# Gate-matrix DRAM layout, an on-chip first gate tile, earlier reload of stored tokens, and pool, memset and load order around the mixer and dense phases

A Trainium2 kernel in Tile, reviewed for correctness before it was run.

## The reference

~~~python
import math
import jax, jax.numpy as jnp
from jax import lax
import numpy as np
D_MODEL = 1024
BATCH = 1
SEQ = 1024
DEPTH = 1
N_META = 16
CHUNK = 128
ROPE_BASE = 10000.0
EPS = 1e-6
MLA_HEADS = 8
MLA_Q_LORA = 384
MLA_KV_LORA = 256
MLA_NOPE = 64
MLA_ROPE = 32
MLA_V = 64
MLA_QK = MLA_NOPE + MLA_ROPE
RET_HEADS = 8
RET_DK = 64
RET_DV = 128
PEER_HEADS = 8
PEER_NKEYS = 128
PEER_EXPERTS = PEER_NKEYS * PEER_NKEYS
PEER_DQ = 128
PEER_TOPK = 16
PEER_BLOCK = 256
IN_SIZES = (MLA_Q_LORA, MLA_KV_LORA, MLA_ROPE, RET_HEADS * RET_DK, RET_HEADS * RET_DK,
            RET_HEADS * RET_DV, RET_HEADS * RET_DV, D_MODEL, D_MODEL)
IN_WIDTH = sum(IN_SIZES)
kernel_name = "hybrid_mla_retention_peer_meta"
def rmsnorm(x, g):
    xf = x.astype(jnp.float32)
    y = xf * lax.rsqrt(jnp.mean(xf * xf, axis=-1, keepdims=True) + EPS)
    return (y * g.astype(jnp.float32)).astype(x.dtype)
def rope(x, pos):
    half = x.shape[-1] // 2
    inv = ROPE_BASE ** (-jnp.arange(half, dtype=jnp.float32) / half)
    ang = pos.astype(jnp.float32)[:, None] * inv[None, :]
    cos, sin = jnp.cos(ang), jnp.sin(ang)
    xf = x.astype(jnp.float32)
    x1, x2 = xf[..., :half], xf[..., half:]
    return jnp.concatenate([x1 * cos - x2 * sin, x1 * sin + x2 * cos], -1).astype(x.dtype)
def causal_block_attention(q, k, v):
    B, H, L, dqk = q.shape
    dv = v.shape[-1]
    nblk = -(-L // CHUNK)
    Lp = nblk * CHUNK
    qp = jnp.pad(q, ((0, 0), (0, 0), (0, Lp - L), (0, 0)))
    kpos = jnp.arange(L)
    scale = 1.0 / math.sqrt(dqk)
    def one_block(i):
        qb = lax.dynamic_slice_in_dim(qp, i * CHUNK, CHUNK, axis=2)
        s = jnp.einsum('bhqd,bhkd->bhqk', qb, k).astype(jnp.float32) * scale
        qpos = i * CHUNK + jnp.arange(CHUNK)
        s = jnp.where(kpos[None, :] <= qpos[:, None], s, -jnp.inf)
        p = jax.nn.softmax(s, axis=-1)
        return jnp.einsum('bhqk,bhkd->bhqd', p.astype(v.dtype), v)
    out = lax.map(one_block, jnp.arange(nblk))
    out = out.transpose(1, 2, 0, 3, 4).reshape(B, H, Lp, dv)
    return out[:, :, :L]
def mla_branch(c_q, c_kv, k_pe, pos, g_q_lora, w_uq, g_kv_lora, w_ukv, g_qk_q, g_qk_k):
    B, L, _ = c_q.shape
    q = (rmsnorm(c_q, g_q_lora) @ w_uq).reshape(B, L, MLA_HEADS, MLA_QK)
    kv = (rmsnorm(c_kv, g_kv_lora) @ w_ukv).reshape(B, L, MLA_HEADS, MLA_NOPE + MLA_V)
    k_nope, v = kv[..., :MLA_NOPE], kv[..., MLA_NOPE:]
    k = jnp.concatenate([k_nope, jnp.broadcast_to(k_pe[:, :, None, :], (B, L, MLA_HEADS, MLA_ROPE))], -1)
    q = rmsnorm(q, g_qk_q).transpose(0, 2, 1, 3)
    k = rmsnorm(k, g_qk_k).transpose(0, 2, 1, 3)
    q = jnp.concatenate([q[..., :MLA_NOPE], rope(q[..., MLA_NOPE:], pos)], -1)
    k = jnp.concatenate([k[..., :MLA_NOPE], rope(k[..., MLA_NOPE:], pos)], -1)
    o = causal_block_attention(q, k, v.transpose(0, 2, 1, 3))
    return o.transpose(0, 2, 1, 3).reshape(B, L, MLA_HEADS * MLA_V)
def retention_branch(q, k, v, gate, pos, g_gn):
    B, L, _ = q.shape
    H, C = RET_HEADS, CHUNK
    q = rope(q.reshape(B, L, H, RET_DK).transpose(0, 2, 1, 3), pos)
    k = rope(k.reshape(B, L, H, RET_DK).transpose(0, 2, 1, 3), pos) * (RET_DK ** -0.5)
    v = v.reshape(B, L, H, RET_DV).transpose(0, 2, 1, 3)
    P = (-N_META) % C
    Lp = L + P
    NC = Lp // C
    padf = lambda t: jnp.pad(t, ((0, 0), (0, 0), (P, 0), (0, 0))).reshape(B, H, NC, C, t.shape[-1])
    qc, kc, vc = padf(q), padf(k), padf(v)
    log_gamma = jnp.log(1.0 - 2.0 ** (-5.0 - jnp.arange(H, dtype=jnp.float32)))
    idx = jnp.arange(C, dtype=jnp.float32)
    diff = idx[:, None] - idx[None, :]
    decay = jnp.where(diff[None] >= 0, jnp.exp(jnp.maximum(diff, 0.0)[None] * log_gamma[:, None, None]), 0.0)
    zeta = jnp.exp((C - 1 - idx)[None, :] * log_gamma[:, None])
    xi = jnp.exp((idx + 1)[None, :] * log_gamma[:, None])
    gamma_c = jnp.exp(C * log_gamma)
    scores = jnp.einsum('bhncd,bhnmd->bhncm', qc, kc) * decay[None, :, None]
    inner = jnp.einsum('bhncm,bhnme->bhnce', scores, vc)
    chunk_kv = jnp.einsum('bhnmd,bhnme->bhnde', kc * zeta[None, :, None, :, None], vc)
    def step(state, kv_n):
        return gamma_c[None, :, None, None] * state + kv_n, state
    init = jnp.zeros((B, H, RET_DK, RET_DV), chunk_kv.dtype)
    _, prev_states = lax.scan(step, init, jnp.moveaxis(chunk_kv, 2, 0))
    prev_states = jnp.moveaxis(prev_states, 0, 2)
    cross = jnp.einsum('bhncd,bhnde->bhnce', qc, prev_states) * xi[None, :, None, :, None]
    y = (inner + cross).reshape(B, H, Lp, RET_DV)[:, :, P:]
    yf = y.astype(jnp.float32)
    mu = jnp.mean(yf, -1, keepdims=True)
    var = jnp.mean((yf - mu) ** 2, -1, keepdims=True)
    yn = ((yf - mu) * lax.rsqrt(var + EPS)).transpose(0, 2, 1, 3).reshape(B, L, H * RET_DV)
    yn = (yn * g_gn.astype(jnp.float32)).astype(gate.dtype)
    return jax.nn.silu(gate) * yn
def mixer_sublayer(h, pos, g_mix, w_in, g_q_lora, w_uq, g_kv_lora, w_ukv, g_qk_q, g_qk_k,
                   w_mla_out, g_ret_gn, w_ret_out, w_mix_out):
    hn = rmsnorm(h, g_mix)
    z = hn @ w_in
    c_q, c_kv, k_pe, r_q, r_k, r_v, r_g, za, zr = jnp.split(z, np.cumsum(IN_SIZES)[:-1].tolist(), axis=-1)
    y_a = mla_branch(c_q, c_kv, k_pe, pos, g_q_lora, w_uq, g_kv_lora, w_ukv, g_qk_q, g_qk_k) @ w_mla_out
    y_r = retention_branch(r_q, r_k, r_v, r_g, pos, g_ret_gn) @ w_ret_out
    merged = jax.nn.sigmoid(za) * y_a + jax.nn.sigmoid(zr) * y_r
    return merged @ w_mix_out
def peer_sublayer(h, g_ffn, w_peer_q, keys_1, keys_2, peer_u, peer_v):
    shape = h.shape
    x = rmsnorm(h, g_ffn).reshape(-1, shape[-1])
    T = x.shape[0]
    q = (x @ w_peer_q).reshape(T, PEER_HEADS, PEER_DQ)
    half = PEER_DQ // 2
    s1 = jnp.einsum('thd,kd->thk', q[..., :half], keys_1).astype(jnp.float32)
    s2 = jnp.einsum('thd,kd->thk', q[..., half:], keys_2).astype(jnp.float32)
    v1, i1 = lax.top_k(s1, PEER_TOPK)
    v2, i2 = lax.top_k(s2, PEER_TOPK)
    cand = (v1[..., :, None] + v2[..., None, :]).reshape(T, PEER_HEADS, PEER_TOPK * PEER_TOPK)
    sc, ci = lax.top_k(cand, PEER_TOPK)
    e1 = jnp.take_along_axis(i1, ci // PEER_TOPK, axis=-1)
    e2 = jnp.take_along_axis(i2, ci % PEER_TOPK, axis=-1)
    eidx = (e1 * PEER_NKEYS + e2).reshape(T, PEER_HEADS * PEER_TOPK)
    gates = jax.nn.softmax(sc, axis=-1).reshape(T, PEER_HEADS * PEER_TOPK).astype(x.dtype)
    pad = (-T) % PEER_BLOCK
    nb = (T + pad) // PEER_BLOCK
    xb = jnp.pad(x, ((0, pad), (0, 0))).reshape(nb, PEER_BLOCK, -1)
    ib = jnp.pad(eidx, ((0, pad), (0, 0))).reshape(nb, PEER_BLOCK, -1)
    gb = jnp.pad(gates, ((0, pad), (0, 0))).reshape(nb, PEER_BLOCK, -1)
    def block(args):
        xt, it, gt = args
        act = jax.nn.gelu(jnp.einsum('td,tkd->tk', xt, peer_u[it]), approximate=False)
        return jnp.einsum('tk,tkd->td', gt * act, peer_v[it])
    y = lax.map(block, (xb, ib, gb)).reshape(nb * PEER_BLOCK, -1)[:T]
    return y.reshape(shape)
def setup_inputs(seed: int = 0) -> dict:
    key = jax.random.key(seed)
    ks = jax.random.split(key, 20)
    f32 = jnp.float32
    nrm = lambda k, s, sc: jax.random.normal(k, s, f32) * sc
    gain = lambda k, s: 1.0 + 0.02 * jax.random.normal(k, s, f32)
    return {
        "x": nrm(ks[0], (BATCH, SEQ, D_MODEL), 1.0),
        "meta_tokens": nrm(ks[1], (N_META, D_MODEL), 1.0),
        "g_mix": gain(ks[2], (DEPTH, D_MODEL)),
        "w_in": nrm(ks[3], (DEPTH, D_MODEL, IN_WIDTH), D_MODEL ** -0.5),
        "g_q_lora": gain(ks[4], (DEPTH, MLA_Q_LORA)),
        "w_uq": nrm(ks[5], (DEPTH, MLA_Q_LORA, MLA_HEADS * MLA_QK), MLA_Q_LORA ** -0.5),
        "g_kv_lora": gain(ks[6], (DEPTH, MLA_KV_LORA)),
        "w_ukv": nrm(ks[7], (DEPTH, MLA_KV_LORA, MLA_HEADS * (MLA_NOPE + MLA_V)), MLA_KV_LORA ** -0.5),
        "g_qk_q": gain(ks[8], (DEPTH, MLA_QK)),
        "g_qk_k": gain(ks[9], (DEPTH, MLA_QK)),
        "w_mla_out": nrm(ks[10], (DEPTH, MLA_HEADS * MLA_V, D_MODEL), (MLA_HEADS * MLA_V) ** -0.5),
        "g_ret_gn": gain(ks[11], (DEPTH, RET_HEADS * RET_DV)),
        "w_ret_out": nrm(ks[12], (DEPTH, RET_HEADS * RET_DV, D_MODEL), (RET_HEADS * RET_DV) ** -0.5),
        "w_mix_out": nrm(ks[13], (DEPTH, D_MODEL, D_MODEL), D_MODEL ** -0.5),
        "g_ffn": gain(ks[14], (DEPTH, D_MODEL)),
        "w_peer_q": nrm(ks[15], (DEPTH, D_MODEL, PEER_HEADS * PEER_DQ), D_MODEL ** -0.5),
        "peer_keys_1": nrm(ks[16], (DEPTH, PEER_NKEYS, PEER_DQ // 2), (PEER_DQ // 2) ** -0.5),
        "peer_keys_2": nrm(ks[17], (DEPTH, PEER_NKEYS, PEER_DQ // 2), (PEER_DQ // 2) ** -0.5),
        "peer_u": nrm(ks[18], (DEPTH, PEER_EXPERTS, D_MODEL), D_MODEL ** -0.5),
        "peer_v": nrm(ks[19], (DEPTH, PEER_EXPERTS, D_MODEL), PEER_HEADS ** -0.5),
    }
def reference(x, meta_tokens, g_mix, w_in, g_q_lora, w_uq, g_kv_lora, w_ukv, g_qk_q, g_qk_k,
              w_mla_out, g_ret_gn, w_ret_out, w_mix_out, g_ffn, w_peer_q, peer_keys_1,
              peer_keys_2, peer_u, peer_v):
    B = x.shape[0]
    meta = jnp.broadcast_to(meta_tokens.astype(x.dtype)[None], (B, N_META, x.shape[-1]))
    h = jnp.concatenate([meta, x], axis=1)
    pos = jnp.arange(h.shape[1])
    for layer in range(DEPTH):
        h = h + mixer_sublayer(h, pos, g_mix[layer], w_in[layer], g_q_lora[layer], w_uq[layer],
                               g_kv_lora[layer], w_ukv[layer], g_qk_q[layer], g_qk_k[layer],
                               w_mla_out[layer], g_ret_gn[layer], w_ret_out[layer], w_mix_out[layer])
        if layer == DEPTH - 1:
            h = h[:, N_META:]
        h = h + peer_sublayer(h, g_ffn[layer], w_peer_q[layer], peer_keys_1[layer], peer_keys_2[layer],
                              peer_u[layer], peer_v[layer])
    return h
_drawn_inputs = setup_inputs
def setup_inputs(seed=0):
    import zlib
    import numpy as np
    out = dict(_drawn_inputs(seed))
    spreads = {}
    factors = {'g_q_lora': 8.0,
     'g_kv_lora': 7.407,
     'g_qk_q': 8.0,
     'g_qk_k': 7.883,
     'g_ret_gn': 28.704,
     'g_ffn': 8.0}
    for name, (base, spread) in spreads.items():
        noise = np.random.default_rng([zlib.crc32(name.encode()), seed]).standard_normal(out[name].shape)
        drawn = base * np.exp(spread * noise) if base else spread * noise
        out[name] = __import__('jax').numpy.asarray(drawn.astype(out[name].dtype))
    for name, factor in factors.items():
        out[name] = (out[name] * factor).astype(out[name].dtype)
    return out
~~~

## The kernel before

This version passed the check below.

Parts that the change does not touch are left out, as marked.

~~~python
from collections import deque
from contextlib import ExitStack
from itertools import chain
import numpy as np
import concourse.bass as bass
import concourse.tile as tile
from concourse import mybir
from concourse._compat import with_exitstack
F32 = mybir.dt.float32
BF16 = mybir.dt.bfloat16
F32R = mybir.dt.float32r
I32 = mybir.dt.int32
U32 = mybir.dt.uint32
AF = mybir.ActivationFunctionType
OP = mybir.AluOpType
AX = mybir.AxisListType
PSUM = bass.MemoryType.PSUM
DRAM = bass.MemoryType.DRAM
P = 128
D = 1024
KD = 8
NMETA = 16
NBLK = 8
GROUPS = ((0, 1, 2), (3, 4), (5, 6, 7))
NGROUP = 1
NGATH = sum(len(g) for g in GROUPS[:NGROUP])
ND = NBLK - NGATH
DT = ND * P
TW = 512
EPS = 1e-6
H = 8
NEG = -1.0e30
NCAND = 80
TS = 32
GE = 8
CB = 8
GLB = 4
AHEAD = 48
RING = 3
ROWS = 5
SPLIT = 3
GTB = 2
DELAY = 8.0
STEPS = (((86, 72), (116, 64), (116, 144)), ((112, 90), (112, 90), (112,)), (80, 50))
HEAD = 20
BUBBLE = 12
LEAVE = ((6, 6, 3), (0, 1, 1))
RATES = ((0.0, 0.0), (0.5, 0.2), (0.3, 0.3), (0.8, 0.2), (0.9, 0.45), (0.0, 0.52))
def shape_constants():
    f = np.float32
    pos = np.arange(NMETA + 1024).astype(f)
    def angles(half):
        inv = np.power(f(10000.0), -np.arange(half, dtype=f) / f(half)).astype(f)
        a = (pos[:, None] * inv[None, :]).astype(f).astype(np.float64)
        return np.cos(a), np.sin(a)
    c, s = angles(16)
    rt = np.zeros((NBLK + 1, P, 2, 2, 16), f)
    full = np.stack([np.stack([c, c], 1), np.stack([-s, s], 1)], 1).astype(f)
    rt[:NBLK] = full[NMETA:].reshape(NBLK, P, 2, 2, 16)
    rt[NBLK, :NMETA] = full[:NMETA]
    rope_mla = rt.reshape(NBLK + 1, P, 64)
    c, s = angles(32)
    mid = 520.0
    ret = np.zeros((4, NBLK + 1, P, 2, 4, 32), f)
    for hp in range(4):
        for seg in range(4):
            h = 2 * hp + seg % 2
            lg = np.log(1.0 - 2.0 ** (-5.0 - h))
            w = np.exp((pos.astype(np.float64) - mid) * lg) if seg < 2 else \
                np.exp(-(pos.astype(np.float64) - mid) * lg) / 8.0
            tab = np.stack([c * w[:, None], s * w[:, None]], 1).astype(f)
            ret[hp, :NBLK, :, :, seg] = tab[NMETA:].reshape(NBLK, P, 2, 32)
            ret[hp, NBLK, :NMETA, :, seg] = tab[:NMETA]
# ... lines 74 to 125 left out
def hybrid_layer(ctx: ExitStack, tc: tile.TileContext, out, a, dbg=None):
    nc = tc.nc
    V, S, T, G = nc.vector, nc.scalar, nc.tensor, nc.gpsimd
    dbg = dbg or {}
    const = ctx.enter_context(tc.tile_pool(name="const", bufs=1))
    work = ctx.enter_context(tc.tile_pool(name="work", bufs=2))
    wp = ctx.enter_context(tc.tile_pool(name="wp", bufs=2))
    ps = ctx.enter_context(tc.tile_pool(name="ps", bufs=2, space=PSUM))
    dram = ctx.enter_context(tc.tile_pool(name="dram", bufs=1, space=DRAM))
    mixers = ExitStack()
    mw = mixers.enter_context(tc.tile_pool(name="mw", bufs=2))
    gat = ctx.enter_context(tc.tile_pool(name="gat", bufs=1, side="right"))
# ... lines 138 to 140 left out
    def pace(cost):
# ... lines 142 to 144 left out
        for k, queue in enumerate(background):
            credit[k] += cost * pacing["rates"][k]
            while queue and credit[k] > 0:
                c = next(queue[0], None)
                if c is None:
                    queue.popleft()
                else:
                    credit[k] -= c
            if not queue:
                credit[k] = 0.0
        pacing["busy"] = False
    def finish(k, leave=0):
        pacing["busy"] = True
        while len(background[k]) > leave:
            for _ in background[k].popleft():
                pass
        pacing["busy"] = False
    def load_const(name, ap, shape):
        t = const.tile(shape, F32, name=name)
        nc.sync.dma_start(t, ap)
        return t
    def bcast(ap, n, off=0):
        return bass.AP(tensor=ap.tensor, offset=ap.offset + off, ap=[[0, P], [1, n]])
    kT_d = dram.tile([H, 96, NMETA + 1024], F32, name="kT_d")
    qT_d = dram.tile([H, 96, 1024], F32, name="qT_d")
    v_d = dram.tile([NBLK + 1, P, 512], F32, name="v_d")
    xn_d = dram.tile([NGATH, P, D], F32, name="xn_d")
    h2_d = dram.tile([NBLK, P, D], F32, name="h2_d")
    xT_d = [[dram.tile([P, KD, P * len(blocks)], F32, name=f"xT_{n}{g}") for n in ("hi", "lo")]
            for g, blocks in enumerate(GROUPS[NGROUP:-1])]
    gate_d = dram.tile([DT // TS, P, P * TS], F32, name="gate_d")
    gl_d = dram.tile([AHEAD, P, DT], F32, name="gl_d")
    mhalf = const.tile([P, 16], F32, name="mhalf")
    V.memset(mhalf, -0.5)
    def rsqrt(v, n, name, bufs=2):
        y = work.tile([P, n], F32, name=name, bufs=bufs)
        G.tensor_tensor(y, v, mhalf[:, 0:n], OP.pow)
        return y
    def split(hi, lo, src):
        S.activation(hi, src, AF.Copy)
        V.tensor_tensor(lo, src, hi.bitcast(F32), OP.subtract)
    def split_piece(m, load):
        raw = wp.tile([P, 1024], F32, name="raw", bufs=RING)
        load(raw[:, :m])
        hi = wp.tile([P, 1024], F32R, name="whi", bufs=SPLIT)
        lo = wp.tile([P, 1024], F32R, name="wlo", bufs=SPLIT)
        split(hi[:, :m], lo[:, :m], raw[:, :m])
        pace(pacing["piece"])
        return hi, lo
    def split_pieces(ap, k, width):
        per = max(1, 1024 // width)
        for j0 in range(0, k, per):
            n = min(per, k - j0)
            hi, lo = split_piece(n * width, lambda r: nc.sync.dma_start(
                r.rearrange("p (j c) -> p j c", j=n), ap[:, j0:j0 + n, :]))
            for j in range(n):
                c = slice(j * width, (j + 1) * width)
                yield hi[:, c], lo[:, c]
    def load_split(*args):
        return list(split_pieces(*args))
    def mm3(o, st, mv, first, last):
        T.matmul(o, st[0], mv[0], start=first, stop=False)
        T.matmul(o, st[0], mv[1], start=False, stop=False)
        T.matmul(o, st[1], mv[0], start=False, stop=last)
    def square_sum(src, acc):
        junk = mw.tile([P, TW], F32, name="zt").bitcast(BF16)
        S.activation(junk[:, :src.shape[-1]], src, AF.Square, accum_out=acc)
    def norm_scale(tiles, name):
        n = len(tiles)
        ss = work.tile([P, n], F32, name=f"ss_{name}")
        v = work.tile([P, n], F32, name=f"v_{name}")
        for k in (slice(0, 1), slice(1, n)):
            for i in range(n)[k]:
                square_sum(tiles[i], ss[:, i:i + 1])
            if range(n)[k]:
                V.tensor_scalar(v[:, k], ss[:, k], 1.0 / D, EPS, op0=OP.mult, op1=OP.add)
                r = rsqrt(v[:, k], len(range(n)[k]), f"r_{name}{k.start}")
                for i in range(n)[k]:
                    yield i, r[:, i - k.start:i - k.start + 1]
    def transposed(dst, src, i):
        for j0 in range(0, KD, 4):
            pt = tr()
# ... lines 227 to 232 left out
    def zacc(name="zacc"):
        return ps.tile([P, 2, 512], F32, name=name, tag="zacc", bufs=3)
    def tr():
        return ps.tile([P, TW], F32, name="tr", bufs=2)
    def interleave(parts, counts, until=None):
        done = [0] * len(parts)
        live = set(range(len(parts)))
# ... lines 240 to 255 left out
    def open_pool(name, side="left"):
        st = ExitStack()
        return st, st.enter_context(tc.tile_pool(name=name, bufs=1, side=side, reuse_waits="tile"))
    class Group:
        pass
    def group(g):
        blocks = GROUPS[g]
        nbk = len(blocks)
        W = P * nbk
# ... lines 265 to 268 left out
        own = Group()
        def pool(name, side="left"):
            return open_pool(f"{name}{g}", side)
        def start(phase):
            pacing["piece"] = 5.2 * nbk / 4
            pacing["rates"] = RATES[phase]
        def open_inputs():
            own.gps, gp = pool("gp", "right" if own.right else "left")
            own.hn = [gp.tile([P, KD, P * nb], F32R, name=n) for n in ("hn_hi", "hn_lo")]
        def znat(ap, width, lhs, n):
            z = zacc().rearrange("p a (b c) -> p (a b) c", b=2)
            for j, w in enumerate(split_pieces(ap, KD, width)):
# ... lines 281 to 285 left out
        def latents():
# ... lines 287 to 289 left out
            for b in every:
                xt = npool.tile([P, D], F32, name="xt", bufs=nb)
# ... lines 292 to 297 left out
            g_mix = npool.tile([P, D], F32, name="g_mix")
# ... lines 299 to 314 left out
            def squares(z, n):
                sq = pp.tile([P, TW], F32, name="sqT", bufs=3)
                S.activation(sq[:, :n * P], z, AF.Square)
                return sq
            def mean_square(sqs, n, name):
# ... lines 320 to 323 left out
                v = work.tile([P, n], F32, name=name)
                V.tensor_scalar(v, pt[:, 0:n], 1.0 / (P * len(sqs)), EPS, op0=OP.mult, op1=OP.add)
                return v
            def latent_T(c, z, n, gcol, dst):
                for j, w in enumerate(split_pieces(a["w_lat"][c], KD, P)):
                    mm3(z, w, [t[:, j, :n * P] for t in hn], j == 0, j == KD - 1)
# ... lines 330 to 334 left out
            ckvT = [pl.tile([P, 2, P * nb], F32R, name=f"ckvT_{n}") for n in ("hi", "lo")]
            cqT = [pl.tile([P, 3, W], F32R, name=f"cqT_{n}") for n in ("hi", "lo")]
            kpe = pl.tile([P, nb, 32], F32, name="kpe")
# ... lines 338 to 346 left out
            kpT = pp.tile([P, TW], F32, name="sqT", bufs=3)
            S.activation(kpT[0:32, :P * nb], pz[0:32, 1, :P * nb], AF.Copy)
            yield
            ss_pe = work.tile([P, nb], F32, name="ss_pe")
# ... lines 351 to 365 left out
            r_kv2 = work.tile([P, nb], F32, name="r_kv2")
            V.scalar_tensor_tensor(r_kv2, r_kv, 1.0 / 96, r_kv, op0=OP.mult, op1=OP.mult)
            m_pe = work.tile([P, nb], F32, name="m_pe")
            V.tensor_scalar(m_pe, ss_pe, 1.0 / 96, EPS, op0=OP.mult, op1=OP.add)
            rt = pl.tile([P, nb, 2, 2, 16], F32, name="rt")
            for i, b in enumerate(every):
                nc.sync.dma_start(rt[:, i].rearrange("p a b c -> p (a b c)"), a["c_rope_mla"][b])
            def g_tables(gr, name, n):
                tg = pl.tile([P, n, 2, 2, 16], F32, name=name)
# ... lines 375 to 382 left out
            kroped = pl.tile([P, nb, 2, 16], F32, name="kroped")
            ktmp = pl.tile([P, nb, 2, 16], F32, name="ktmp")
# ... lines 385 to 390 left out
            def head_tiles(n):
                sq = pp.tile([P, 576], F32, name="sq")
                nat = pp.tile([P, 768], F32, name="nat", bufs=2)
                return sq[:, :n], nat
            def to_heads(nat, store, scale):
                m, nh = nat.shape[1], nat.shape[2]
                per = 4 // m
                st = pp.tile([P, 1024], F32, name="headT", bufs=1)
# ... lines 399 to 410 left out
            def key_unit(c, i0, m, w):
# ... lines 412 to 419 left out
                def rest():
# ... lines 421 to 423 left out
                    ss = work.tile([P, m, 4], F32, name="ssh")
# ... lines 425 to 428 left out
                    rn = work.tile([P, m, 4], F32, name="rn")
# ... lines 430 to 434 left out
                    vn = pp.tile([P, 2, 4, 64], F32, name="vn")
# ... lines 436 to 448 left out
            def query_unit(c, w):
# ... lines 450 to 455 left out
                def rest():
# ... lines 457 to 459 left out
                    ss = work.tile([P, nbk, 2], F32, name="ssh")
# ... lines 461 to 480 left out
            units += [(("w_uq", c, 3, 192), query_unit, (c,)) for c in range(4)]
            held, before = {}, None
            def hold(k):
                if k < len(units) and units[k][0] not in held:
                    name, c, n, width = units[k][0]
                    held.clear()
                    held[units[k][0]] = load_split(a[name][c], n, width)
                return held[units[k][0]] if k < len(units) else None
            for k, (_, project, args) in enumerate(units):
                now = project(*args, hold(k))
                hold(k + 1)
                yield
                if before:
                    yield from before
                next(now)
                yield
                before = now
            yield from before
            pps.close()
            pls.close()
        def retention(hp):
            rp, qb, hn = own.rp, own.qb, own.hn
            zs = yield from znat(a["w_nat"][3 * hp], 256, hn, nb)
            tab = rp.tile([P, nb, 2, 4, 32], F32, name="rtab")
            tb = a["c_rope_ret"][hp].rearrange("p n (a s c) -> p n a s c", a=2, s=4)
            nc.sync.dma_start(tab[:, 0:nbk], tb[:, blocks[0]:blocks[0] + nbk])
            if meta:
                nc.sync.dma_start(tab[:, nbk], tb[:, NBLK])
            qk = rp.tile([P, nb, 4, 2, 32], F32, name="qk")
            tb2 = rp.tile([P, nb, 4, 2, 32], F32, name="yn")
            for i, z in enumerate(zs):
                z4 = z.rearrange("p (s b c) -> p s b c", s=4, b=2)
                cb, sb = tab[:, i, 0], tab[:, i, 1]
                V.tensor_tensor(qk[:, i], z4, cb.unsqueeze(2).to_broadcast([P, 4, 2, 32]), OP.mult)
                for s in range(2):
                    V.tensor_tensor(tb2[:, i, :, s], z4[:, :, 1 - s], sb, OP.mult)
# ... lines 517 to 519 left out
            yield
            vz = yield from znat(a["w_nat"][3 * hp + 1], 256, hn, nb)
            vr = rp.tile([P, nb, 256], F32, name="vr")
            for i, z in enumerate(vz):
                S.activation(vr[:, i], z, AF.Copy)
            yield
            pt = tr()
            for i in range(nbk):
                T.transpose(pt[:, P * i:P * i + P], qn[:, i, 0:128], ident)
            for s in range(2):
                S.activation(qb[64 * s:64 * s + 64, :, s], pt[64 * s:64 * s + 64, :W].rearrange("p (n t) -> p n t", n=nbk),
                             AF.Copy)
            pt = tr()
            for i in range(nbk):
                T.transpose(pt[:, P * i:P * i + P], qn[:, i, 128:256], ident)
            kTr = rp.tile([P, nbk, P], F32, name="kTr")
            S.activation(kTr.rearrange("p n t -> p (n t)"), pt[:, :W], AF.Copy)
            pz = zacc().rearrange("p a (b c) -> p (a b) c", b=2)
            for i in range(nbk):
                T.matmul(pz[:, i], kTr[:, i], qb[:, i].rearrange("p s t -> p (s t)"), start=True, stop=True)
            at = rp.tile([P, 2 * nbk, P], F32, name="at")
# ... lines 541 to 543 left out
            def add_state(i):
# ... lines 545 to 548 left out
                new = mw.tile([P, P], F32, name=f"state{hp}")
# ... lines 550 to 565 left out
            st6 = work.tile([P, n2, 6], F32, name="st6")
            mv = work.tile([P, n2, 2], F32, name="mv")
# ... lines 568 to 570 left out
            v = work.tile([P, n2], F32, name="v_gn")
            V.tensor_scalar(v, mv[:, :, 1], EPS, None, op0=OP.add)
            rs = rsqrt(v, n2, "rs_gn")
            nm = work.tile([P, n2], F32, name="nm_gn")
            V.scalar_tensor_tensor(nm, mv[:, :, 0], -1.0, rs, op0=OP.mult, op1=OP.mult)
            yn = rp.tile([P, n2, P], F32, name="yn")
# ... lines 577 to 581 left out
            th = rp.tile([P, nbk, 256], F32, name="at")
            yr = rp.tile([P, nbk, 256], F32, name="vr")
# ... lines 584 to 609 left out
        def load_head(h):
            kT = own.ap.tile([P, nk], F32, name="kT", bufs=2)
            nc.sync.dma_start(kT[0:96], kT_d[h, :, 0:nk])
            qT = own.ap.tile([P, W], F32, name="qT", bufs=2)
            nc.sync.dma_start(qT[0:96], qT_d[h, :, t0:t0 + W])
            vm = blocks[-1] + 1
            vh = own.ap.tile([P, vm + 1, 64], F32, name="vh", bufs=2)
# ... lines 617 to 620 left out
        def softmax(i, b, kT, qT):
# ... lines 622 to 631 left out
            mx = work.tile([P, 4], F32, name="mx")
# ... lines 633 to 640 left out
            pr = own.ap.tile([P, nk], F32, name="pr", bufs=2)
            l = work.tile([P, 4], F32, name="l")
# ... lines 643 to 652 left out
        def values(h, i, b, vh, sc, pr):
# ... lines 654 to 664 left out
            for c in range(-1, b + 1, 4):
                m = min(4, b + 1 - c)
                pt = sc[:, (c + 1) // 4 % 2]
                for k in range(m):
                    if c + k < 0:
                        T.transpose(pt[0:NMETA, 0:P], pr[:, 0:NMETA], ident)
                    else:
                        k0 = NMETA + P * (c + k)
                        T.transpose(pt[:, P * k:P * k + P], pr[:, k0:k0 + P], ident)
                pT = own.ap.tile([P, 4, P], F32, name="pT", bufs=3)
                if c < 0:
                    S.activation(pT[0:NMETA, 0], pt[0:NMETA, 0:P], AF.Copy)
                    if m > 1:
                        S.activation(pT[:, 1:m].rearrange("p c t -> p (c t)"), pt[:, P:P * m], AF.Copy)
                else:
                    S.activation(pT[:, 0:m].rearrange("p c t -> p (c t)"), pt[:, 0:P * m], AF.Copy)
                ready.append((c, m, pT))
                yield
                if len(ready) > 1:
                    product()
            while ready:
                product()
            S.activation(own.oT[h // 2][64 * (h % 2):64 * (h % 2) + 64, P * i:P * i + P], oo, AF.Copy)
        def open_mix():
            finish(0, LEAVE[0][g])
            own.mps, mp = pool("mp")
            own.oT = [mp.tile([P, W], F32, name=f"oT{k}") for k in range(4)]
            own.yT = [mp.tile([P, W], F32, name=f"yT{k}") for k in range(KD)]
            own.rps, own.rp = pool("rp")
            own.qb = own.rp.tile([P, nbk, 2, P], F32, name="qbd")
            V.memset(own.qb, 0.0)
            own.retentions = chain(*(retention(hp) for hp in range(4)))
        def mix():
            start(1)
            aps, own.ap = pool("ap")
            interleave([own.retentions, attention()], STEPS[0][g])
            aps.close()
            own.rps.close()
        def open_merge(following):
            finish(0, LEAVE[1][g])
            start(2)
            if following and following.right:
                following.open_inputs()
            own.hls, hl = pool("hl", "right")
            parts = []
            for k, src in enumerate(own.oT + own.yT):
                parts.append([hl.tile([P, W], F32R, name=f"mix_{n}{k}") for n in ("hi", "lo")])
                split(*parts[-1], src)
            own.mps.close()
            own.oTs, own.yTs = parts[:4], parts[4:]
            if following and not following.right:
                following.open_inputs()
            own.tps, tp = pool("tp", "right")
            own.mg = tp.tile([P, KD, W], F32, name="mg")
        def merge():
            mg = own.mg
            for c in range(KD):
                for s, src in enumerate((own.oTs, own.yTs)):
                    pz = zacc()
                    for j, w in enumerate(split_pieces(a["w_z"][2 * c + s], KD, P)):
                        mm3(pz[:, 0, :W], w, [t[:, j, :W] for t in own.hn], j == 0, j == KD - 1)
                        if j % 2:
                            yield
                    n = len(src)
                    for j, w in enumerate(split_pieces(a["w_ret" if s else "w_mla"][c], n, P)):
                        mm3(pz[:, 1, :W], w, src[j], j == 0, j == n - 1)
                        if j % 2:
                            yield
                    th = mw.tile([P, TW], F32, name="zt")[:, :W]
                    S.activation(th, pz[:, 0, :W], AF.Tanh, scale=0.5)
                    V.scalar_tensor_tensor(th if s else mg[:, c], th, 1.0, pz[:, 1, :W], op0=OP.add, op1=OP.mult)
                    if s:
                        V.tensor_tensor(mg[:, c], mg[:, c], th, OP.add)
        def output():
            if not own.right:
                own.gps.close()
            mts, mt = pool("mt")
            mT = [mt.tile([P, KD, W], F32R, name=n) for n in ("mT_hi", "mT_lo")]
            for c in range(KD):
                S.activation(mT[0][:, c], own.mg[:, c], AF.Copy, scale=0.5)
                V.scalar_tensor_tensor(mT[1][:, c], own.mg[:, c], 0.5, mT[0][:, c].bitcast(F32),
                                       op0=OP.mult, op1=OP.subtract)
            own.tps.close()
            own.hls.close()
            finish(0)
            for pools in routing:
                pools.close()
            routing.clear()
            if own.right:
                own.gps.close()
            ktp = None
            if not last:
                if g >= NGROUP:
                    ktp = ctx.enter_context(tc.tile_pool(name=f"kt{g}", bufs=1, side="right", reuse_waits="tile"))
                fcs, fc = pool("fc", "right")
                scs = [pool(f"sc{i}_", "right") for i in reversed(range(nbk))][::-1]
            xps, xp = pool("xp", "right")
            xT = [xp.tile([P, KD, W], F32R, name=n) for n in ("xT_hi", "xT_lo")]
            hps, hp_ = pool("h2", "right")
            h2 = hp_.tile([P, nbk, D], F32, name="h2")
            for i, b in enumerate(blocks):
                nc.sync.dma_start(h2[:, i], a["x"][P * b:P * b + P])
            def residual(i, c, z):
                V.tensor_tensor(h2[:, i, 256 * c:256 * c + 256], z, h2[:, i, 256 * c:256 * c + 256], OP.add)
            for c in range(3):
                for i, z in enumerate(drained(znat(a["w_mix"][c], 256, mT, nbk))):
                    residual(i, c, z)
            w = load_split(a["w_mix"][3], KD, 256)
            start(0)
            for i in range(nbk):
                if i % 2 == 0:
                    pz = zacc()
                for j in range(KD):
                    mm3(pz[:, i % 2, 0:256], [t[:, j, P * i:P * i + P] for t in mT], w[j], j == 0, j == KD - 1)
                residual(i, 3, pz[:, i % 2, 0:256])
            mts.close()
            fps, fp = pool("fp", "right")
            g_ffn = fp.tile([P, D], F32, name="g_ffn")
            nc.sync.dma_start(g_ffn, bcast(a["g_ffn"], D))
            for i, r in norm_scale([h2[:, i] for i in range(nbk)], "f"):
                b = blocks[i]
                xn = fp.tile([P, D], F32, name="xnt", bufs=2)
                V.scalar_tensor_tensor(xn, h2[:, i], r, g_ffn, op0=OP.mult, op1=OP.mult)
                nc.sync.dma_start(h2_d[b], h2[:, i])
                if g < NGROUP:
                    nc.sync.dma_start(xn_d[b], xn)
# ... lines 791 to 800 left out
            scores = [p.tile([P, H, 256], F32, name="sc") for _, p in scs]
# ... lines 802 to 827 left out
    def top_tiles(n, p):
        return [(p.tile([P, H, 2, 16], F32, name=f"top_v{i}"), p.tile([P, H, 2, 16], U32, name=f"top_i{i}"))
                for i in range(n)]
    def queries(h, xT, n, p):
# ... lines 832 to 834 left out
        qs = p.tile([P, P * n], F32, name="qs", bufs=2)
# ... lines 836 to 846 left out
    def top16(tv, ti, src):
# ... lines 848 to 850 left out
        w = work.tile([P, 128], F32, name="topw", bufs=3)
# ... lines 852 to 854 left out
    def choose(b, tv, ti, fp, ktp=None):
        v1, v2 = tv[:, :, 0], tv[:, :, 1]
        cand = fp.tile([P, H, NCAND], F32, name="cand")
# ... lines 858 to 862 left out
        sv = fp.tile([P, H, 16], F32, name="sv")
        si = fp.tile([P, H, 16], U32, name="si")
# ... lines 865 to 868 left out
        sx = fp.tile([P, H, 16], F32, name="sx")
        V.tensor_tensor(sx, sv, sv[:, :, 0:1].to_broadcast([P, H, 16]), OP.subtract)
        S.activation(sx, sx, AF.Exp)
        sm = work.tile([P, H], F32, name="sm")
        V.tensor_reduce(sm, sx, AX.X, OP.add)
        V.reciprocal(sm, sm)
        gate = fp.tile([P, 128], F32, name="gate") if ktp else work.tile([P, 128], F32, name="gate", bufs=NGATH)
        V.tensor_tensor(gate.rearrange("p (h k) -> p h k", h=H), sx, sm.unsqueeze(2).to_broadcast([P, H, 16]), OP.mult)
        sh = fp.tile([P, 128], I32, name="sh")
        pf = fp.tile([P, 128], F32, name="pf")
        w1 = fp.tile([P, 128], F32, name="w1")
        w2 = fp.tile([P, 128], F32, name="w2")
        rc = fp.tile([P, 16, 2, H], BF16, name="rc")
# ... lines 882 to 894 left out
        ib = fp.tile([P, 16, 2 * H], BF16, name="ib")
        V.tensor_copy(ib.rearrange("p i (s h) -> p h s i", s=2), ti)
        e12 = fp.tile([P, 2, 128], F32, name="e12")
        ev = e12.rearrange("p s (h k) -> p k s h", h=H)
        rf = rc.rearrange("p k s h -> p k (s h)")
        for k0 in range(0, 16, 8):
            oh = fp.tile([P, 8, 16, 2 * H], BF16, name="oh")
# ... lines 902 to 909 left out
        if not ktp:
            eidx = work.tile([P, 128], I32, name="eidx", bufs=NGATH)
# ... lines 912 to 917 left out
        kt = ktp.tile([P, 2, P], BF16, name=f"kt{b}")
        S.activation(kt.rearrange("p a b -> p (a b)"), pt[:, 0:2 * P], AF.Copy)
        gT = ktp.tile([P, P], F32, name=f"gT{b}")
        S.activation(gT, pt[:, 2 * P:3 * P], AF.Copy)
        return kt, gT
    def gathered(b, eidx, gate):
        rows = deque()
        def fetch(table, k):
            row = wp.tile([P, D], F32, name="row", bufs=ROWS)
# ... lines 927 to 931 left out
        xn = gat.tile([P, D], F32, name="xn", bufs=1)
        nc.sync.dma_start(xn, xn_d[b])
        acc = [gat.tile([P, D], F32, name="acc", bufs=1)]
        nc.sync.dma_start(acc[0], h2_d[b])
        dots = work.tile([P, 128], F32, name="dots")
        yield 6.0
        for n in range(256):
            while todo and len(rows) < ROWS - 1:
                fetch(*todo.pop())
            row, k = rows.popleft(), n % 128
            if n < 128:
                op = V.scalar_tensor_tensor(row, row, 1.0, xn, op0=OP.mult, op1=OP.mult, accum_out=dots[:, k:k + 1])
            else:
                if not k:
                    S.activation(dots, dots, AF.Gelu)
                    V.tensor_tensor(dots, dots, gate, OP.mult)
                if k == 1:
                    acc.append(gat.tile([P, D], F32, name="xn", bufs=1))
                    op = V.tensor_scalar(acc[1], row, dots[:, k:k + 1], None, op0=OP.mult)
                else:
                    op = V.scalar_tensor_tensor(acc[k % 2], row, dots[:, k:k + 1], acc[k % 2], op0=OP.mult, op1=OP.add)
            tc.keep_in_program_order(op)
            yield 1.2
        V.tensor_tensor(acc[0], acc[0], acc[1], OP.add)
        nc.sync.dma_start(out[P * b:P * b + P], acc[0])
    def gate_matrix(i, kt, gT, iota_2, p):
        stage = {}
        def products(t8, pairs):
            t0 = t8 // TS * TS
            if t8 == t0:
                stage[0] = p.tile([P, P, TS], F32, name="stage", bufs=2)
            pg = zacc()
            oa, ob = pairs
            for t in range(8):
                T.matmul(pg[:, t // 4, P * (t % 4):P * (t % 4) + P], oa[:, t // 2, :, t % 2], ob[:, t // 2, :, t % 2],
                         start=True, stop=True)
            S.activation(stage[0][:, :, t8 - t0:t8 - t0 + 8].rearrange("p e (q t) -> p e q t", q=2),
                         pg.rearrange("p q (t e) -> p e q t", t=4), AF.Copy)
            if t8 == t0 + TS - 8:
                nc.sync.dma_start(gate_d[(P * i + t0) // TS], stage[0].rearrange("p e t -> p (e t)"))
        pending = None
        for t8 in range(0, P, 8):
            at = lambda t: t.rearrange("p (q r) -> p q r", r=2).unsqueeze(2).to_broadcast([P, 4, P, 2])
            eq = [p.tile([P, 4, P, 2], BF16, name=f"eq{n}", bufs=2) for n in range(2)]
            for n in range(2):
                V.tensor_tensor(eq[n], iota_2.unsqueeze(1).to_broadcast([P, 4, P, 2]), at(kt[:, n, t8:t8 + 8]), OP.is_equal)
            pairs = [p.tile([P, 4, P, 2], F32, name=n, bufs=2) for n in ("oa", "ob")]
            S.activation(pairs[0], eq[0], AF.Copy)
            V.tensor_tensor(pairs[1], eq[1], at(gT[:, t8:t8 + 8]), OP.mult)
            if pending:
                products(*pending)
            pending = (t8, pairs)
            yield 1.7
        products(*pending)
    def dense(xT):
        nt = DT // TS
        pacing["rates"] = RATES[3]
        last = GROUPS[-1]
        segments = [(xT, len(last) * P)]
        xdp = ctx.enter_context(tc.tile_pool(name="xd", bufs=1, side="right", reuse_waits="tile"))
        for g, blocks in enumerate(GROUPS[NGROUP:-1]):
            w = P * len(blocks)
            t = [xdp.tile([P, KD, w], F32R, name=f"x_{n}{g}") for n in ("hi", "lo")]
            per = 1024 // w
            for dst, src in zip(t, xT_d[g]):
                for j in range(0, KD, per):
                    n = min(per, KD - j)
                    raw = wp.tile([P, 1024], F32, name="raw", bufs=RING)
                    nc.sync.dma_start(raw[:, :n * w].rearrange("p (j c) -> p j c", j=n), src[:, j:j + n])
                    S.activation(dst[:, j:j + n].rearrange("p j c -> p (j c)"), raw[:, :n * w], AF.Copy)
            segments.insert(g, (t, w))
        starts = [sum(w for _, w in segments[:k]) for k in range(len(segments))]
        order = list(range(len(segments)))
        ups, up = ExitStack(), None
        up = ups.enter_context(tc.tile_pool(name="up", bufs=1, reuse_waits="tile"))
        def scores(e):
            hi, lo = split_piece(1024, lambda r: nc.sync.dma_start(r, a["peer_ut"][e].rearrange("p c e -> p (c e)")))
            gl = up.tile([P, DT], F32, name="gl", bufs=GLB)
            for n in order:
                x, w = segments[n]
                pu = tr()
                for j in range(KD):
                    c = slice(P * j, P * j + P)
                    mm3(pu[:, :w], (hi[:, c], lo[:, c]), [t[:, j] for t in x], j == 0, j == KD - 1)
                S.activation(gl[:, starts[n]:starts[n] + w], pu[:, :w], AF.Gelu)
            return gl
        def routes():
            kts, ktp = open_pool("ktl", "right")
            fcs, fc = open_pool("fcd", "right")
            n = len(last)
            top = top_tiles(n, fc)
            for h in range(H):
                first_top16(h, top, key_scores(queries(h, xT, n, fc), n))
                yield 1.85 * n
            for i, b in enumerate(last):
                found = yield from choose(b, *top[i], fc, ktp)
                routed.append(found)
            fcs.close()
            pacing["rates"] = RATES[4]
            gms, gm = open_pool("gm")
            iota_2 = gm.tile([P, P, 2], BF16, name="iota_2")
            V.tensor_copy(iota_2, iota.unsqueeze(2).to_broadcast([P, P, 2]))
            for i, (kt, gT) in enumerate(routed):
                yield from gate_matrix(i, kt, gT, iota_2, gm)
            gms.close()
            kts.close()
        pacing["piece"] = 1.3 * ND
        background[0].append(routes())
        credit[0] = -DELAY
        for e in range(AHEAD):
            nc.sync.dma_start(gl_d[e], scores(e))
        finish(0)
        pacing["rates"] = RATES[5]
        vps = ExitStack()
        vp = vps.enter_context(tc.tile_pool(name="vp", bufs=1, reuse_waits="tile"))
        ys = []
        for b in range(NGATH, NBLK):
            ys.append(vp.tile([P, D], F32, name=f"y{b}"))
            nc.sync.dma_start(ys[-1], h2_d[b])
        gts = deque()
        def gate_tile(e):
            gts.append(vp.tile([P, nt, 4, TS], F32, name="gt", bufs=GTB))
            nc.sync.dma_start(gts[-1], gate_d[:, :, TS * e:TS * e + 4 * TS].rearrange("n p (e t) -> p n e t", e=4))
        def activations(e):
            if e >= AHEAD:
                return scores(e)
            gl = up.tile([P, DT], F32, name="gl", bufs=GLB)
            nc.sync.dma_start(gl, gl_d[e])
            return gl
        def weights(e, gl):
            if e % 4 == 0:
                if e != es[0]:
                    gts.popleft()
                if e != es[-4]:
                    gate_tile(es[es.index(e) + 4])
            V.tensor_tensor(gl.rearrange("p (n t) -> p n t", t=TS), gts[0][:, :, e % 4],
                            gl.rearrange("p (n t) -> p n t", t=TS), OP.mult)
            hi = vp.tile([P, DT], F32R, name="c_hi", bufs=CB)
            lo = vp.tile([P, DT], F32R, name="c_lo", bufs=CB)
            split(hi, lo, gl)
            return hi, lo
        es = [4 * n + k for n in sorted(range(P // 4), key=lambda n: (n + 0.5) / AHEAD if 4 * n < AHEAD else
                                        (n + 0.5 - AHEAD / 4) / (P - AHEAD)) for k in range(4)]
        gate_tile(es[0])
        for e0 in range(0, P, GE):
            group = es[e0:e0 + GE]
            ne = len(group)
            cw = []
            gls = deque()
            for n, e in enumerate(group):
                gls.append(activations(e))
                if n:
                    cw.append(weights(group[n - 1], gls.popleft()))
            cw.append(weights(group[-1], gls.popleft()))
            for s in range(2):
                acc = [zacc() for _ in range(0, ND, 2)]
                for e in range(0, ne, 2):
                    hi, lo = split_piece(1024, lambda r: nc.sync.dma_start(
                        r, a["peer_vt"][group[e] // 2, s].rearrange("p e d -> p (e d)")))
                    for i0 in range(0, ND, 2):
                        for k in range(2):
                            c = slice(512 * k, 512 * k + 512)
                            for i in range(i0, min(i0 + 2, ND)):
                                mm3(acc[i // 2][:, i % 2], [t[:, P * i:P * i + P] for t in cw[e + k]],
                                    (hi[:, c], lo[:, c]), e + k == 0, e + k == ne - 1)
                for i in range(ND):
                    y = ys[i][:, 512 * s:512 * s + 512]
                    V.tensor_tensor(y, acc[i // 2][:, i % 2], y, OP.add)
        for i in range(ND):
            nc.sync.dma_start(out[P * (NGATH + i):P * (NGATH + i) + P], ys[i])
        vps.close()
        ups.close()
    groups = [group(g) for g in range(len(GROUPS))]
    groups[0].open_inputs()
    groups[0].open_mix()
    first = groups[0].latents()
    pacing["piece"] = 0.0
    next(first)
    ident = load_const("ident", a["c_ident"], [P, P])
    g_cols = load_const("g_cols", a["g_cols"], [P, 13])
    g_gn, g_ql, g_kvl = g_cols[:, 0:8], g_cols[:, 8:11], g_cols[:, 11:13]
    g_gnh = const.tile([P, 8], F32, name="g_gnh")
    V.tensor_scalar(g_gnh, g_gn, 0.5, None, op0=OP.mult)
    mask_a, mask_r = (mw.tile([P, P], F32, name=n, bufs=1) for n in ("mask_a", "mask_r"))
    nc.sync.dma_start(mask_a, a["c_mask_a"])
    mask_b, ident_b = (mw.tile([P, P], BF16, name=n, bufs=1) for n in ("mask_b", "ident_b"))
# ... lines 1118 to 1121 left out
    iota_i = const.tile([P, 16, 2 * H], BF16, name="iota_i")
# ... lines 1123 to 1125 left out
    gqk = const.tile([P, 2], F32, name="gqk")
# ... lines 1127 to 1130 left out
    gk96 = const.tile([P, 1], F32, name="gk96")
    V.tensor_tensor(gk96, gqk[:, 0:1], gqk[:, 1:2], OP.mult)
    ones = const.tile([P, 1], F32, name="ones")
    V.memset(ones, 1.0)
    keys = const.tile([P, 256], F32, name="keys")
# ... lines 1136 to 1152 left out
def kernel(**inputs):
# ... lines 1154 to 1157 left out
    for name, arr in layout(inputs).items():
        arrays[f"in_{name}_dram"] = arr
        aps[name] = nc.dram_tensor(f"in_{name}_dram", arr.shape, mybir.dt.from_np(arr.dtype),
                                   kind="ExternalInput").ap()
    out = nc.dram_tensor("out_0_dram", (1024, D), F32, kind="ExternalOutput").ap()
# ... lines 1163 to 1167 left out
~~~

## The change

The change shortens the stalls where the dense expert phase starts and where the mixer phases hand over. The gate matrix in DRAM becomes expert-major, so each later gate tile reads one long run per partition, and the first gate tile is filled straight from the staging buffer without a DRAM round trip. The stored tokens of the middle group are reloaded during the last group's output phase. The residual loads, the zeroing of the block-diagonal query buffer and the attention pool are moved so that they wait on less.

~~~diff
--- before.py
+++ after.py
@@ -40,9 +40,9 @@
 ROWS = 5
 SPLIT = 3
 GTB = 2
 DELAY = 8.0
-STEPS = (((86, 72), (116, 64), (116, 144)), ((112, 90), (112, 90), (112,)), (80, 50))
+STEPS = (((86, 72), (116, 64), (116, 144)), ((112, 90), (112, 100), (112,)), (80, 50))
 HEAD = 20
 BUBBLE = 12
 LEAVE = ((6, 6, 3), (0, 1, 1))
 RATES = ((0.0, 0.0), (0.5, 0.2), (0.3, 0.3), (0.8, 0.2), (0.9, 0.45), (0.0, 0.52))
@@ -171,9 +171,9 @@
     xn_d = dram.tile([NGATH, P, D], F32, name="xn_d")
     h2_d = dram.tile([NBLK, P, D], F32, name="h2_d")
     xT_d = [[dram.tile([P, KD, P * len(blocks)], F32, name=f"xT_{n}{g}") for n in ("hi", "lo")]
             for g, blocks in enumerate(GROUPS[NGROUP:-1])]
-    gate_d = dram.tile([DT // TS, P, P * TS], F32, name="gate_d")
+    gate_d = dram.tile([P // 4, P, DT // TS, 4 * TS], F32, name="gate_d")
     gl_d = dram.tile([AHEAD, P, DT], F32, name="gl_d")
     mhalf = const.tile([P, 16], F32, name="mhalf")
     V.memset(mhalf, -0.5)
     def rsqrt(v, n, name, bufs=2):
@@ -505,8 +505,10 @@
             tb = a["c_rope_ret"][hp].rearrange("p n (a s c) -> p n a s c", a=2, s=4)
             nc.sync.dma_start(tab[:, 0:nbk], tb[:, blocks[0]:blocks[0] + nbk])
             if meta:
                 nc.sync.dma_start(tab[:, nbk], tb[:, NBLK])
+            if not hp:
+                V.memset(qb, 0.0)
             qk = rp.tile([P, nb, 4, 2, 32], F32, name="qk")
             tb2 = rp.tile([P, nb, 4, 2, 32], F32, name="yn")
             for i, z in enumerate(zs):
                 z4 = z.rearrange("p (s b c) -> p s b c", s=4, b=2)
@@ -689,18 +691,21 @@
             finish(0, LEAVE[0][g])
             own.mps, mp = pool("mp")
             own.oT = [mp.tile([P, W], F32, name=f"oT{k}") for k in range(4)]
             own.yT = [mp.tile([P, W], F32, name=f"yT{k}") for k in range(KD)]
+            own.aps = None
+            if g:
+                own.aps, own.ap = pool("ap")
             own.rps, own.rp = pool("rp")
             own.qb = own.rp.tile([P, nbk, 2, P], F32, name="qbd")
-            V.memset(own.qb, 0.0)
             own.retentions = chain(*(retention(hp) for hp in range(4)))
         def mix():
             start(1)
-            aps, own.ap = pool("ap")
+            if not g:
+                own.aps, own.ap = pool("ap")
             interleave([own.retentions, attention()], STEPS[0][g])
-            aps.close()
-            own.rps.close()
+            for pools in (own.rps, own.aps) if g else (own.aps, own.rps):
+                pools.close()
         def open_merge(following):
             finish(0, LEAVE[1][g])
             start(2)
             if following and following.right:
@@ -757,8 +762,10 @@
                 if g >= NGROUP:
                     ktp = ctx.enter_context(tc.tile_pool(name=f"kt{g}", bufs=1, side="right", reuse_waits="tile"))
                 fcs, fc = pool("fc", "right")
                 scs = [pool(f"sc{i}_", "right") for i in reversed(range(nbk))][::-1]
+            if last:
+                segments.extend(stored_tokens())
             xps, xp = pool("xp", "right")
             xT = [xp.tile([P, KD, W], F32R, name=n) for n in ("xT_hi", "xT_lo")]
             hps, hp_ = pool("h2", "right")
             h2 = hp_.tile([P, nbk, D], F32, name="h2")
@@ -953,9 +960,23 @@
             tc.keep_in_program_order(op)
             yield 1.2
         V.tensor_tensor(acc[0], acc[0], acc[1], OP.add)
         nc.sync.dma_start(out[P * b:P * b + P], acc[0])
-    def gate_matrix(i, kt, gT, iota_2, p):
+    segments = []
+    def stored_tokens():
+        xdp = ctx.enter_context(tc.tile_pool(name="xd", bufs=1, side="right", reuse_waits="tile"))
+        for g, blocks in enumerate(GROUPS[NGROUP:-1]):
+            w = P * len(blocks)
+            t = [xdp.tile([P, KD, w], F32R, name=f"x_{n}{g}") for n in ("hi", "lo")]
+            per = 1024 // w
+            for dst, src in zip(t, xT_d[g]):
+                for j in range(0, KD, per):
+                    n = min(per, KD - j)
+                    raw = wp.tile([P, 1024], F32, name="raw", bufs=RING)
+                    nc.sync.dma_start(raw[:, :n * w].rearrange("p (j c) -> p j c", j=n), src[:, j:j + n])
+                    S.activation(dst[:, j:j + n].rearrange("p j c -> p (j c)"), raw[:, :n * w], AF.Copy)
+            yield t, w
+    def gate_matrix(i, kt, gT, iota_2, p, first):
         stage = {}
         def products(t8, pairs):
             t0 = t8 // TS * TS
             if t8 == t0:
@@ -967,15 +988,18 @@
                          start=True, stop=True)
             S.activation(stage[0][:, :, t8 - t0:t8 - t0 + 8].rearrange("p e (q t) -> p e q t", q=2),
                          pg.rearrange("p q (t e) -> p e q t", t=4), AF.Copy)
             if t8 == t0 + TS - 8:
-                nc.sync.dma_start(gate_d[(P * i + t0) // TS], stage[0].rearrange("p e t -> p (e t)"))
+                n, (e, gt) = (P * i + t0) // TS, first
+                nc.sync.dma_start(gate_d[:, :, n].rearrange("q p c -> p q c"), stage[0].rearrange("p (q e) t -> p q (e t)", e=4))
+                S.activation(gt[:, n], stage[0][:, e:e + 4], AF.Copy)
         pending = None
         for t8 in range(0, P, 8):
             at = lambda t: t.rearrange("p (q r) -> p q r", r=2).unsqueeze(2).to_broadcast([P, 4, P, 2])
             eq = [p.tile([P, 4, P, 2], BF16, name=f"eq{n}", bufs=2) for n in range(2)]
             for n in range(2):
-                V.tensor_tensor(eq[n], iota_2.unsqueeze(1).to_broadcast([P, 4, P, 2]), at(kt[:, n, t8:t8 + 8]), OP.is_equal)
+                tc.keep_in_program_order(V.tensor_tensor(
+                    eq[n], iota_2.unsqueeze(1).to_broadcast([P, 4, P, 2]), at(kt[:, n, t8:t8 + 8]), OP.is_equal))
             pairs = [p.tile([P, 4, P, 2], F32, name=n, bufs=2) for n in ("oa", "ob")]
             S.activation(pairs[0], eq[0], AF.Copy)
             V.tensor_tensor(pairs[1], eq[1], at(gT[:, t8:t8 + 8]), OP.mult)
             if pending:
@@ -986,25 +1010,17 @@
     def dense(xT):
         nt = DT // TS
         pacing["rates"] = RATES[3]
         last = GROUPS[-1]
-        segments = [(xT, len(last) * P)]
-        xdp = ctx.enter_context(tc.tile_pool(name="xd", bufs=1, side="right", reuse_waits="tile"))
-        for g, blocks in enumerate(GROUPS[NGROUP:-1]):
-            w = P * len(blocks)
-            t = [xdp.tile([P, KD, w], F32R, name=f"x_{n}{g}") for n in ("hi", "lo")]
-            per = 1024 // w
-            for dst, src in zip(t, xT_d[g]):
-                for j in range(0, KD, per):
-                    n = min(per, KD - j)
-                    raw = wp.tile([P, 1024], F32, name="raw", bufs=RING)
-                    nc.sync.dma_start(raw[:, :n * w].rearrange("p (j c) -> p j c", j=n), src[:, j:j + n])
-                    S.activation(dst[:, j:j + n].rearrange("p j c -> p (j c)"), raw[:, :n * w], AF.Copy)
-            segments.insert(g, (t, w))
+        segments.append((xT, len(last) * P))
         starts = [sum(w for _, w in segments[:k]) for k in range(len(segments))]
         order = list(range(len(segments)))
         ups, up = ExitStack(), None
         up = ups.enter_context(tc.tile_pool(name="up", bufs=1, reuse_waits="tile"))
+        gtp = ups.enter_context(tc.tile_pool(name="gtp", bufs=1, reuse_waits="tile"))
+        es = [4 * n + k for n in sorted(range(P // 4), key=lambda n: (n + 0.5) / AHEAD if 4 * n < AHEAD else
+                                        (n + 0.5 - AHEAD / 4) / (P - AHEAD)) for k in range(4)]
+        gts = deque([gtp.tile([P, nt, 4, TS], F32, name="gt", bufs=GTB)])
         def scores(e):
             hi, lo = split_piece(1024, lambda r: nc.sync.dma_start(r, a["peer_ut"][e].rearrange("p c e -> p (c e)")))
             gl = up.tile([P, DT], F32, name="gl", bufs=GLB)
             for n in order:
@@ -1031,9 +1047,9 @@
             gms, gm = open_pool("gm")
             iota_2 = gm.tile([P, P, 2], BF16, name="iota_2")
             V.tensor_copy(iota_2, iota.unsqueeze(2).to_broadcast([P, P, 2]))
             for i, (kt, gT) in enumerate(routed):
-                yield from gate_matrix(i, kt, gT, iota_2, gm)
+                yield from gate_matrix(i, kt, gT, iota_2, gm, (es[0], gts[0]))
             gms.close()
             kts.close()
         pacing["piece"] = 1.3 * ND
         background[0].append(routes())
@@ -1046,13 +1062,11 @@
         vp = vps.enter_context(tc.tile_pool(name="vp", bufs=1, reuse_waits="tile"))
         ys = []
         for b in range(NGATH, NBLK):
             ys.append(vp.tile([P, D], F32, name=f"y{b}"))
-            nc.sync.dma_start(ys[-1], h2_d[b])
-        gts = deque()
         def gate_tile(e):
-            gts.append(vp.tile([P, nt, 4, TS], F32, name="gt", bufs=GTB))
-            nc.sync.dma_start(gts[-1], gate_d[:, :, TS * e:TS * e + 4 * TS].rearrange("n p (e t) -> p n e t", e=4))
+            gts.append(gtp.tile([P, nt, 4, TS], F32, name="gt", bufs=GTB))
+            nc.sync.dma_start(gts[-1].rearrange("p n e t -> p n (e t)"), gate_d[e // 4])
         def activations(e):
             if e >= AHEAD:
                 return scores(e)
             gl = up.tile([P, DT], F32, name="gl", bufs=GLB)
@@ -1069,11 +1083,8 @@
             hi = vp.tile([P, DT], F32R, name="c_hi", bufs=CB)
             lo = vp.tile([P, DT], F32R, name="c_lo", bufs=CB)
             split(hi, lo, gl)
             return hi, lo
-        es = [4 * n + k for n in sorted(range(P // 4), key=lambda n: (n + 0.5) / AHEAD if 4 * n < AHEAD else
-                                        (n + 0.5 - AHEAD / 4) / (P - AHEAD)) for k in range(4)]
-        gate_tile(es[0])
         for e0 in range(0, P, GE):
             group = es[e0:e0 + GE]
             ne = len(group)
             cw = []
@@ -1082,8 +1093,11 @@
                 gls.append(activations(e))
                 if n:
                     cw.append(weights(group[n - 1], gls.popleft()))
             cw.append(weights(group[-1], gls.popleft()))
+            if not e0:
+                for b, y in zip(range(NGATH, NBLK), ys):
+                    nc.sync.dma_start(y, h2_d[b])
             for s in range(2):
                 acc = [zacc() for _ in range(0, ND, 2)]
                 for e in range(0, ne, 2):
                     hi, lo = split_piece(1024, lambda r: nc.sync.dma_start(
~~~

## The check

The check is the build for the chip, then a run in the instruction-level simulator with its race detector on. The run must end, and the outputs must be finite and agree with the reference within bounds. The ways it can end:

A. it passes
B. a data race: two accesses to the same memory (SBUF, PSUM or DRAM) that nothing orders, a PSUM bank conflict among them
C. a semaphore race: a wait that different increments can meet, or an increment or clear that is not ordered with a wait and can change what the wait sees
D. deadlock or hang: instructions wait on each other for ever, whether the build finds the cycle, the simulator stops, or the run times out
E. NaN or inf turns up in an output or on the way
F. wrong values: finite, but they differ from the reference by more than the check allows
G. a read of memory that was never written or still holds another tile's data, or an access out of bounds
H. the build refuses the kernel: no space, an operand or instruction that the hardware rules do not allow, or a check of the builder such as low-precision accumulation
I. the chip stops the program with an error

## The review, before the run

**Gate layout.** `stage` is `[p, e, t]`. The store views it as `"p (q e) t -> p q (e t)"` and writes `gate_d[:, :, n].rearrange("q p c -> p q c")`. Both sides are [128, 32, 128], so `gate_d[q, p, n, 32*e+t]` holds `stage[p, 4q+e, t]`. The reader takes `gate_d[e // 4]`, which is [128, 20, 128], into `"p n e t -> p n (e t)"`. The argument is always a multiple of 4 because `es` is built as `4 * n + k`. The mapping equals the old one.

The store has 128·32 = 4096 runs of 512 B, about 256 per DMA engine. That is far below the 65,535 limit in the Trainium skill's "DMA: Bandwidth & Descriptors". The 20 stores touch disjoint `n`, and each read overlaps all of them. Tile must order a strided, permuted write before a contiguous read. The old code needed the mirror of this, with contiguous writes and a permuted read.

**First gate tile.** `es[0]` is 48: the sort key of n=12 is 0.5/80, below 0.5/48 for n=0. `S.activation(gt[:, n], stage[0][:, e:e + 4], AF.Copy)` copies [P,4,32] to [P,4,32]. `n` runs over 5 blocks × 4 = 20 = `nt`, so every column is written. `finish(0)` drains `routes()` before the first `weights` call. That call skips `popleft`, since `e != es[0]` is false, and loads `es[4]`. Later calls pop before allocating, so at most two `gt` tiles live in `GTB = 2` slots, under one name in one pool.

**Space.** The risk is that `gtp` now coexists with `gm`.
- Gate phase: up 10240, gt 20480, gm 57856 (stage 32768, eq 8192, oa/ob 16384, iota 512) and ktl 3072, total 91648 B.
- Final phase, unchanged in total: up 10240, gt 20480, y 20480, c_hi/c_lo 40960, total 92160 B.

Everything else open is the same in both, so the new peak stays 512 B under one that already fitted. In the last output phase `xd` adds 16 KiB. That group opens no `fc` or `sc` pools, which cost other groups more.

**Stored tokens.** The middle group's `xT_d` should be written in its own output phase, which precedes the last one; the elided lines must confirm this. `segments` becomes [(group 1, 256), (xT, 384)], the same order as the old `insert(g, …)`. `xd` now lies under `xp` on the right stack and lives until `ctx` unwinds. Explicitly closed pools still nest.

**Mixer pools.** For g>0 the order is mp, ap, rp, closed as rps, aps, then mps. For g=0 the old order remains. Both are last-in first-out, with the same total space.

**Query buffer.** `V.memset(qb, 0.0)` runs in `retention(0)` before the first `S.activation(qb[64 * s:…])`. The chain runs hp 0 first, so the off-diagonal halves are zero before any matmul reads them. Only one memset per group is needed, since each head pair rewrites the same halves.

**Residual tiles.** The `ys` loads are issued inside `if not e0`, before the first `V.tensor_tensor(y, acc…, y, OP.add)`. All five tiles are covered by `zip(range(NGATH, NBLK), ys)`.

**Program-order pins.** The two `eq` compares join the chain used by `gathered`. The `eq` slots (2) and `oa`/`ob` slots (2, with a one-step lag) suffice in program order. Rows hold at most four outstanding plus the row in use against `ROWS = 5`. Every edge therefore points forward, and no cycle appears.

**STEPS.** 90 to 100 changes only the interleaving ratio of group 1's merge with its partner. The shown generators' live tiles do not grow with the ratio.

**Numerics.** The copies are fp32 and the order of sums is unchanged. PSUM use is unchanged.

The least trusted place is the SBUF budget while `gm` is open, with 512 B to spare, followed by the enlarged program-order chain.

Chances: A 87%, B 2%, C 1%, D 4%, E 0.5%, F 1.5%, G 1%, H 2.5%, I 0.5%.

Forecast: A

## The result

The version passed the check. It also gave the right result on a Trainium2 chip.

## Which parts matter

Each of these was run through the same check:

- the change without its part at lines 971 to 1002 (from `nc.sync.dma_start(gate_d[(P * i + t0) // TS], stage[0].rearrange("p e `) of the kernel before: was refused by the build ("AssertionError: in_.size() = 524288, out.size() = 327680 in_.shape = (128, 4096), out.shape = (128, 20, 128) /   line 148, in pace: c = next(queue[0], None) /   line 1060, in routes: yield from gate_matrix(i, kt, gT, iota_2, gm, (es[0], gts[0]))")
- the change without its part at lines 1050 to 1086 (from `nc.sync.dma_start(ys[-1], h2_d[b])`) of the kernel before: was refused by the build ("IndexError: slice (Some(1536), Some(1664), None) for dimension 2 is out of range [0, 20] for [32, 128, 20, 128] /   line 1180, in kernel: hybrid_layer(tc, out, aps) /   line 1167, in hybrid_layer: dense(rest)")

## Why

**Gate layout: the place where both runs were refused.** `gate_d` is now `[P // 4, P, DT // TS, 4 * TS]`, that is [32, 128, 20, 128], so the store and the load had to change with it.

- With the store left old, together with the rest of lines 971 to 1002 (the first-tile copy, the pinned compares and the reload in `dense`), the build refused: `in_.size() = 524288, out.size() = 327680`. That is 128·4096 staged elements against 128·20·128 in one new first-axis entry.
- With the load left old, together with the rest of lines 1050 to 1086 (the `ys` loads among them), it refused at `slice (Some(1536), Some(1664), None)` on a dimension of 20. Since 1536 = 32·48, the first gate tile does belong to `es[0]` = 48.

In the full change the store writes `gate_d[:, :, n].rearrange("q p c -> p q c")` from `"p (q e) t -> p q (e t)"`. Element (p, 4q+e, t) therefore lands at [q, p, n, 32e+t]. The load takes `gate_d[e // 4]` and finds it as tile [p, n, e, t]. The 20 stores, one per `n`, are separate, and each load overlaps all of them. Tile's dependency tracking orders them, since the code has no wait of its own. The race detector raised nothing.

**First gate tile.** `S.activation(gt[:, n], stage[0][:, e:e + 4], AF.Copy)` uses e = 48 as an expert index, and `n` covers all 20 slices. `finish(0)` drains `routes()` before `weights` is first called. A slip to `e // 4` here would copy experts 12 to 15. The shapes would match, the values would be finite, and the first four experts handled would get the wrong gates (not run).

**Gate slots.** There are two `gt` slots. At `es[0]` nothing is popped and the tile for `es[4]` is requested. Afterwards each request follows a `popleft`, so at most two tiles live at a time.

**Token order.** `segments.extend(stored_tokens())` runs before `segments.append((xT, len(last) * P))`. The middle group keeps columns 0 to 255 and the last group 256 to 639. The gate index `(P * i + t0) // TS` counts tokens in that order, provided the left-out lines fill `routed` in group order. Reversing the two calls would pair gates with other tokens' activations, with no shape to object (not run).

**Query buffer.** `V.memset(qb, 0.0)` under `if not hp` precedes the two `S.activation(qb[64 * s:...` writes and the matmul that reads all of `qb[:, i]`. The writes overlap the memset, so Tile orders them. Later head pairs rewrite only the same halves. Placed after those writes it would erase the queries; left out, the matmul would read bytes of `qb` that nothing in this tile's life had written (both not run).

**Residual tiles.** The `h2_d[b]` loads stand under `if not e0`, before the first `V.tensor_tensor(y, acc[i // 2][:, i % 2], y, OP.add)`. After the `s` loop they would come too late (not run).

**Pools and space.** For g > 0, `ap` opens before `rp`, and the closing order is `(own.rps, own.aps)`; group 0 keeps the old order. While `gm` is open, the pools `up`, `gtp`, `gm` and `ktl` hold 91,648 bytes per partition. The final phase holds 92,160, as it did before.

**Pinned compares.** The `eq` compares join the program order that `gathered` uses. Their output slots wait on earlier copies, products, matmuls and stores; in the code shown, none of these waits on a later gather operation. The run ended.

**Not settled.** No run isolates the first-tile copy, the pinned compares, the memset move, the pool order, the earlier token reload, the late `ys` loads or the STEPS value. No timing is shown, so whether the change is faster is unknown.

## On a chip

The version also gave the right result on a Trainium2 chip, so the values are confirmed there as well as in the simulator. A simulator pass alone leaves open how the chip times its DMAs: the Trainium skill, in "DMA: Bandwidth & Descriptors", says two DMAs on one queue are not ordered, so the `gate_d` loads rest on waits for the stores' full completion. Speed on the chip is not shown.

## The review in hindsight

The forecast was right. The deciding step was writing the layout as one formula, "`gate_d[q, p, n, 32*e+t]` holds `stage[p, 4q+e, t]`", and then checking the reader against it. The derived `es[0]` of 48 was later confirmed by the 1536 in the second refusal.

One gap is real but harmless. The space comparison covered the `gm` phase and the final phase, but not the interval when `fcd` is open beside `up`, `gtp` and `ktl`. The tiles visible there (`top_v`, `top_i`, `qs` and those in `choose`) come to 22,016 bytes against 57,856 for `gm`. That phase is lower unless the left-out lines add a great deal. For g > 0 `ap` is also open from `open_mix` on instead of from `mix`, and the review did not sum that interval; the build found the space.

The remark that the old code needed "the mirror" of the strided dependency was a fair reason to expect Tile to order the DRAM traffic, though not a proof of it.

## What to carry to other kernels

When a DRAM scratch tensor changes axis order, write one formula for where the writer puts an element and read it back through the reader's view. The two runs with only one side converted were refused because the new shape has other extents; a slip that keeps the extents would not be stopped that way. When a load, memset or pool opening moves, find its first reader and check that the move stays ahead of it, then sum space again for every phase in which the pool is now open. For DMA traffic through the scratch tensor, look for an order that rests on completion and not on a shared queue, as the Trainium skill's DMA page requires.
